# A change to a kernel

A Trainium2 kernel in Tile. Each change is traced through the code before it is run; then its result is given, and at the end why.

## The inputs

From the reference program:

~~~python
D_MODEL = 1024
BATCH = 1
SEQ = 512
DEPTH = 1
CHUNK = 64
Q_BLOCK = 128
EPS = 1e-6
ROPE_THETA = 10000.0
MLA_HEADS = 8
MLA_Q_RANK = 384
MLA_KV_RANK = 256
MLA_NOPE = 64
MLA_ROPE = 32
MLA_V = 64
GLA_HEADS = 4
GLA_DK = 64
GLA_DV = 128
GLA_GATE_RANK = 16
GLA_TAU = 16.0
N_BRANCH = 2
PEER_HEADS = 8
PEER_NKEYS = 128
PEER_HALF = 128
PEER_TOPK = 16
PEER_BLOCK = 128
PEER_EXPERTS = PEER_NKEYS * PEER_NKEYS
IN_SIZES = (MLA_Q_RANK, MLA_KV_RANK, MLA_ROPE, GLA_HEADS * GLA_DK, GLA_HEADS * GLA_DK, GLA_HEADS * GLA_DV, GLA_GATE_RANK, GLA_HEADS * GLA_DV, N_BRANCH * D_MODEL)
IN_WIDTH = sum(IN_SIZES)
kernel_name = 'hybrid_mla_gla_peer_block'
_drawn_inputs = setup_inputs
def setup_inputs(seed: int = 0) -> dict:
    key = jax.random.key(seed)
    ks = jax.random.split(key, 24)
    L, D = DEPTH, D_MODEL
    f32 = jnp.float32
    def nrm(k, shape, fan_in):
        return jax.random.normal(k, shape, f32) * (fan_in ** -0.5)
    def gain(k, shape):
        return 1.0 + 0.01 * jax.random.normal(k, shape, f32)
    x = jax.random.normal(ks[0], (BATCH, SEQ, D), f32)
    offset = jax.random.randint(ks[1], (BATCH, 1), 0, 4096, dtype=jnp.int32)
    positions = offset + jnp.arange(SEQ, dtype=jnp.int32)[None, :]
    return {
        'x': x,
        'positions': positions,
        'g_mix': gain(ks[2], (L, D)),
        'w_in': nrm(ks[3], (L, D, IN_WIDTH), D),
        'g_q_lat': gain(ks[4], (L, MLA_Q_RANK)),
        'w_qb': nrm(ks[5], (L, MLA_Q_RANK, MLA_HEADS * (MLA_NOPE + MLA_ROPE)), MLA_Q_RANK),
        'g_kv_lat': gain(ks[6], (L, MLA_KV_RANK)),
        'w_kvb': nrm(ks[7], (L, MLA_KV_RANK, MLA_HEADS * (MLA_NOPE + MLA_V)), MLA_KV_RANK),
        'w_a2': nrm(ks[8], (L, GLA_GATE_RANK, GLA_HEADS * GLA_DK), GLA_GATE_RANK),
        'b_a2': 0.1 * jax.random.normal(ks[9], (L, GLA_HEADS * GLA_DK), f32),
        'g_gla': gain(ks[10], (L, GLA_HEADS, GLA_DV)),
        'w_branch_a': nrm(ks[11], (L, MLA_HEADS * MLA_V, D), MLA_HEADS * MLA_V),
        'w_branch_b': nrm(ks[12], (L, GLA_HEADS * GLA_DV, D), GLA_HEADS * GLA_DV),
        'w_out': nrm(ks[13], (L, D, D), D),
        'g_ffn': gain(ks[14], (L, D)),
        'w_peer_q': nrm(ks[15], (L, D, PEER_HEADS * 2 * PEER_HALF), D),
        'peer_sub_keys': nrm(ks[16], (L, PEER_HEADS, 2, PEER_NKEYS, PEER_HALF), PEER_HALF),
        'peer_u': nrm(ks[17], (L, PEER_EXPERTS, D), D),
        'peer_v': nrm(ks[18], (L, PEER_EXPERTS, D), PEER_HEADS * PEER_TOPK),
        'g_final': gain(ks[19], (D,)),
    }
def setup_inputs(seed=0):
    import zlib
    import numpy as np
    out = dict(_drawn_inputs(seed))
    spreads = {}
    factors = {'g_mix': 7.426,
     'g_q_lat': 35.08,
     'g_kv_lat': 38.502,
     'b_a2': 3.729,
     'g_gla': 44.556,
     'g_ffn': 64.0,
     'g_final': 32.226}
    for name, (base, spread) in spreads.items():
        noise = np.random.default_rng([zlib.crc32(name.encode()), seed]).standard_normal(out[name].shape)
        drawn = base * np.exp(spread * noise) if base else spread * noise
        out[name] = jnp.asarray(drawn.astype(out[name].dtype))
    for name, factor in factors.items():
        out[name] = (out[name] * factor).astype(out[name].dtype)
    return out
~~~

## The kernel

This version passes the check below. Parts that the changes do not touch are left out, as marked.

~~~python
import math
from contextlib import ExitStack
import numpy as np
import concourse.bass as bass
import concourse.tile as tile
from concourse import mybir
from concourse._compat import with_exitstack
F32 = mybir.dt.float32
F32R = mybir.dt.float32r
BF = mybir.dt.bfloat16
F16 = mybir.dt.float16
I32 = mybir.dt.int32
U32 = mybir.dt.uint32
AF = mybir.ActivationFunctionType
OP = mybir.AluOpType
AX = mybir.AxisListType
PSUM = bass.MemoryType.PSUM
DRAM = bass.MemoryType.DRAM
D = 1024
T = 512
NC_D = D // 128
CHUNK = 64
EPS = 1e-6
QR, KVR, NOPE, ROPE, HV = 384, 256, 64, 32, 64
MH = 8
GH, GDK, GDV, GRANK, TAU = 4, 64, 128, 16, 16.0
PH, NK, TOPK = 8, 128, 16
NEG = -3.0e38
NA = 5
NF = 5
XAT = 120
VH, VL = 4, 3
CB = 4
VB = 4
PSH = ()
P15 = 8
AMID = (13, 15)
G1, GO = 0.125, 0.5
LEAD = 3000.0
GX, LAG = 3, 1
K1, K2 = (1, 3), (2, 7)
XB = 3
WB = 3
NGATE = 10
EARLY = list(range(16 - NGATE, 16))
FILL = (8, 1, 3)
FS, FV = (0, 0, 0, 0), (0, 2, 0, 2)
GT = 128
ND = T - GT
GC = 0.125
GBUF = 4
LEAVE = 8
BEFORE = 3
INV_FREQ = [float.fromhex(s) for s in (
# ... lines 55 to 58 left out
PAIRS = [TOPK // (a + 1) for a in range(TOPK)]
OFFS = [sum(PAIRS[:a]) for a in range(TOPK)]
NCAND = sum(PAIRS)
C_ID, C_IOTA = 0, 128
C_IND, C_INVF, C_SGN, C_STEP = 256, 258, 259, 260
C_GMIX, C_GQ, C_GKV, C_GGLA, C_GFFN = 276, 284, 287, 289, 293
NCONST = 301
def _consts():
    c = np.zeros((128, C_GMIX), np.float32)
    c[:, C_ID:C_ID + 128] = np.eye(128, dtype=np.float32)
    j = np.arange(128)
    c[:, C_IOTA:C_IOTA + 128] = j[None, :]
    c[:, C_IND] = j < CHUNK
    c[:, C_IND + 1] = j >= CHUNK
    c[:, C_INVF] = np.array(INV_FREQ, np.float32)[j % 16]
    c[:, C_SGN] = np.where(j % 32 < 16, -1.0, 1.0)
    c[:, C_STEP:C_STEP + TOPK] = [0] + PAIRS[:-1]
    return c
def _chunk_mask():
    j = np.arange(128)
    return ((j[:, None] > j[None, :]) & (j[:, None] // CHUNK == j[None, :] // CHUNK)).astype(np.float32)
def layout(x, positions, g_mix, w_in, g_q_lat, w_qb, g_kv_lat, w_kvb, w_a2, b_a2, g_gla, w_branch_a,
           w_branch_b, w_out, g_ffn, w_peer_q, peer_sub_keys, peer_u, peer_v, g_final):
    a = {}
    ct = np.ascontiguousarray
    def col(v):
        return ct(v.reshape(-1, 128).T)
# ... lines 86 to 104 left out
    kv = w_kvb[0].reshape(2, 128, MH, 128)
    a["wk"] = ct(kv[..., :64].reshape(2, 128, 4, 128).transpose(1, 2, 0, 3))
    a["wv"] = ct(kv[..., 64:].reshape(2, 128, 512).transpose(1, 0, 2))
    a["wa2"] = np.concatenate([w_a2[0], b_a2], axis=0)
    wa = w_branch_a[0].reshape(4, 128, 8, 128).transpose(2, 1, 0, 3)
    wb = w_branch_b[0].reshape(4, 128, 8, 128).transpose(2, 1, 0, 3)
    a["wab"] = ct(np.concatenate([wa, wb], axis=2))
    a["wo"] = ct(w_out[0].reshape(NC_D, 128, 8, 128).transpose(2, 1, 0, 3))
    a["wpq"] = ct(w_peer_q[0].reshape(NC_D, 128, 16, 128).transpose(2, 1, 0, 3))
    a["keys"] = ct(peer_sub_keys[0].reshape(16, 128, 128).transpose(2, 0, 1))
    a["u"] = ct(peer_u[0].reshape(128, 128, NC_D, 128).transpose(0, 3, 2, 1))
    a["uv"] = np.concatenate([peer_u[0], peer_v[0]], axis=1)
    a["v"] = ct(peer_v[0].reshape(128, 128, D))
    return a
def _free(x):
    n = 1
    for d in list(x.shape)[1:]:
        n *= d
    return n
class Metered:
    def __init__(self, engine, cost):
        self._engine, self._cost, self.ns = engine, cost, 0.0
    def __getattr__(self, name):
        f = getattr(self._engine, name)
        if not callable(f):
            return f
        def call(*args, **kw):
            self.ns += self._cost(name, args, kw)
            return f(*args, **kw)
        return call
def _dve_ns(name, args, kw):
    aps = [x for x in list(args) + list(kw.values()) if hasattr(x, "shape")]
    if not aps or name == "dma_start":
        return 0.0
    n = max(_free(x) for x in aps)
    short = all(x.dtype == F16 for x in aps if _free(x) == n)
    if name in ("tensor_tensor", "tensor_add") and short:
        n /= 2
    if name in ("tensor_scalar", "tensor_copy"):
        n /= 4 if short else 2
    return 110.0 + 1.13 * n
def _pe_ns(name, args, kw):
    if name == "transpose":
        return 112.0
    if name != "matmul":
        return 0.0
    out, w = args[0], args[1]
    n = _free(out)
    if w.dtype == F32:
        return 2 * max(112.0, n / 1.2 + 4)
    if w.dtype == F16:
        return n / 2.4 + 4.0
    return max(107.0, n / 2.4) + 13.0
@with_exitstack
def body(ctx, tc, a, out):
    nc = tc.nc
    pe, act, dve, pool, sp = (Metered(nc.tensor, _pe_ns), nc.scalar, Metered(nc.vector, _dve_ns), nc.gpsimd, nc.sync)
    ctx.enter_context(tc.manual_schedule())
    sb = ctx.enter_context(tc.tile_pool(name="sb", bufs=1))
    dr = ctx.enter_context(tc.tile_pool(name="dr", bufs=1, space=DRAM))
    ps = ctx.enter_context(tc.tile_pool(name="ps", bufs=1, space=PSUM))
    NT = T // 128
    cst = sb.tile([128, NCONST], F32, name="cst")
    ones = sb.tile([128, 128], F32, name="ones")
    ident = cst[:, C_ID:C_ID + 128]
    def cc(i, n=1):
        return cst[:, i:i + n]
    queue, raws, ready = [], {}, {}
    pos_of = {}
    state = {"loaded": 0, "split": 0}
    def want(key, src, n, view):
        pos_of[key] = len(queue)
        queue.append((key, src, n, view))
    def load_one():
        i = state["loaded"]
        if i < len(queue):
            raw = sb.tile([128, 1024], F32, name="raw", bufs=3)
            sp.dma_start(raw[:, :queue[i][2]], queue[i][1])
            raws[i] = raw
            state["loaded"] += 1
    half = []
    lo_home = [pool]
    def split_hi():
        i = state["split"]
        key, _, n, view = queue[i]
        raw = raws.pop(i)
        hi = sb.tile([128, 1024], F32R, name="whi", bufs=WB)
        lo = sb.tile([128, 1024], F32R, name="wlo", bufs=WB)
        act.activation(hi[:, :n], raw[:, :n], AF.Copy)
        half.append((key, n, view, raw, hi, lo))
        state["split"] += 1
    def split_lo(lo_eng=None):
        key, n, view, raw, hi, lo = half.pop(0)
        (lo_eng or lo_home[0]).tensor_tensor(lo[:, :n], raw[:, :n], hi[:, :n], op=OP.subtract)
        ready[key] = (view(hi[:, :n]), view(lo[:, :n]))
        load_one()
    def split_one(lo_eng=None):
        split_hi()
        split_lo(lo_eng)
    later = []
    def run(n=1000):
        for _ in range(n):
            if later:
                later.pop(0)()
    def weights(key):
        while half:
            split_lo()
        while state["split"] < min(pos_of[key] + 2, len(queue)):
            split_one()
        run(1)
        return ready.pop(key)
    def v8(x):
        return x.rearrange("p (c m) -> p c m", m=128)
    def w1(mt):
        want(("w1", mt), a["w1"][mt].rearrange("p c m -> p (c m)"), 1024, v8)
# ... lines 220 to 245 left out
    for e in range(len(AMID), 128):
        want(("u", e), a["u"][e].rearrange("p c m -> p (c m)"), 1024, v8)
    def mm3(out, w, x, first, last):
        pe.matmul(out, w[0], x[0], start=first, stop=False)
        pe.matmul(out, w[0], x[1], start=False, stop=False)
        pe.matmul(out, w[1], x[0], start=False, stop=last)
    def acc(out, ws, xs):
        n = len(ws)
        for i, (w, x) in enumerate(zip(ws, xs)):
            mm3(out, w, x, i == 0, i == n - 1)
    def pairs(hl, n):
        return [(hl[0][:, c], hl[1][:, c]) for c in range(n)]
    def pmm(name="pmm"):
        return ps.tile([128, T], F32, name=name, bufs=4 if name == "pmm" else 2)
    fx = ExitStack()
    fr = fx.enter_context(tc.tile_pool(name="fr", bufs=1))
    tp = [fr, 6]
    def tmp(dt=F32, n=T):
        return tp[0].tile([128, n], dt, name="tmp", bufs=tp[1])
    def split(hi, lo, src, lo_eng=None):
        act.activation(hi, src, AF.Copy)
        (lo_eng or dve).tensor_tensor(lo, src, hi, op=OP.subtract)
    def split_gain(dst, c, src, gain):
        act.activation(dst[0][:, c], src, AF.Copy, scale=gain)
        dve.scalar_tensor_tensor(dst[1][:, c], src, gain, dst[0][:, c], op0=OP.mult, op1=OP.subtract)
    def rstd(sq, n, r, defer=False):
        p = pmm("pst")
        pe.matmul(p, ones, sq, start=True, stop=True)
        ms = tmp()
        dve.tensor_scalar(ms, p, 1.0 / n, EPS, op0=OP.mult, op1=OP.add)
        def first():
            act.activation(r, ms, AF.Ln)
            act.activation(r, r, AF.Exp, scale=-0.5)
        def second():
            u = tmp()
            dve.scalar_tensor_tensor(u, r, -0.5, r, op0=OP.mult, op1=OP.mult)
            dve.tensor_tensor(u, u, ms, op=OP.mult)
            dve.scalar_tensor_tensor(r, u, 1.5, r, op0=OP.add, op1=OP.mult)
# ... lines 284 to 288 left out
    def squares(tiles):
        s = None
        for x in tiles:
            q = tmp()
            act.activation(q, x, AF.Square)
            if s is None:
                s = q
            else:
                dve.tensor_tensor(s, s, q, op=OP.add)
        return s
    xT = fr.tile([128, NC_D, T], F32, name="x16")
# ... lines 300 to 307 left out
    wa2 = fr.tile([GRANK + 1, GH * GDK], F32, name="wa2")
    pool.dma_start(wa2, a["wa2"])
    tri = fr.tile([128, 128], F32, name="tri")
    pool.dma_start(tri, a["tri"])
    pool.memset(ones, 1.0)
    h = [sb.tile([128, NC_D, T], F32R, name="act_hi"), sb.tile([128, NC_D, T], F32R, name="act_lo")]
    hx = pairs(h, NC_D)
    ssx = fr.tile([128, T], F32, name="rB", bufs=2)
# ... lines 316 to 318 left out
    def input_square(c):
        q = tmp() if c else ssx
        act.activation(q, xT[:, c], AF.Square)
        if c:
            dve.tensor_tensor(ssx, ssx, q, op=OP.add)
    later += [lambda c=c: [input_square(2 * c), input_square(2 * c + 1)] for c in range(4)]
    def further(key):
        if not half and state["split"] <= min(pos_of[key] + 2, len(queue) - 1):
            split_hi()
    def proj(key, xs=None, bank="pmm"):
        w = weights(key)
        p = pmm(bank)
        acc(p if key[0] != "u" else p[:, GT:], pairs(w, NC_D), xs or hx)
        if key[0] != "u":
            further(key)
        return p
    qlt = [fr.tile([128, 3, T], F32, name="t1"), fr.tile([128, 2, T], F32, name="t2")]
    ql = [qlt[0][:, i] for i in range(3)] + [qlt[1][:, i] for i in range(2)]
    rX = sb.tile([128, T], F32, name="r2")
    cosT = fr.tile([128, T], F32, name="cosT")
    sinT = fr.tile([128, T], F32, name="sinT")
    def rope_tables():
        pool.dma_start(posi, bass.AP(tensor=a["pos"].tensor, offset=a["pos"].offset, ap=[[0, 128], [1, T]]))
        two_pi = 2.0 * math.pi
        c1 = round(two_pi * 2 ** 9) / 2 ** 9
# ... lines 344 to 348 left out
        dve.tensor_scalar(ang, ang, cc(C_INVF), None, op0=OP.mult)
# ... lines 350 to 358 left out
        dve.tensor_scalar(sinT, ang, cc(C_SGN), None, op0=OP.mult)
        dve.scalar_tensor_tensor(ang, ang, -1.0, ang, op0=OP.mult, op1=OP.max)
        dve.tensor_scalar(cosT, ang, -1.0, math.pi / 2, op0=OP.mult, op1=OP.add)
        def sines():
            act.activation(sinT, sinT, AF.Sin)
            act.activation(cosT, cosT, AF.Sin)
# ... lines 365 to 379 left out
    for tt in range(NT):
        pe.matmul(rc[:, tt:tt + 1], rX[0:1, tt * 128:(tt + 1) * 128], ones[0:1, 0:1], start=True, stop=True)
    rcol = fr.tile([128, NT], F32, name="rcol")
    dve.tensor_copy(rcol, rc[:, :NT])
    lrT = fr.tile([128, T], F32, name="lrT")
# ... lines 385 to 394 left out
    la = sb.tile([128, NT, 256], F32, name="la")
    z = sb.tile([128, NT, 256], F32, name="kd")
    pv = [pmm() for _ in range(NT)]
    pk = [pmm("pk") for _ in range(2)]
    gv = fr.tile([128, NT, 512], F32, name="t6")
    kT = fr.tile([128, MH, T], F32, name="big2")
    for c in range(NC_D):
# ... lines 402 to 404 left out
        for tt in range(NT):
# ... lines 406 to 412 left out
        if c == 2:
            rq = fr.tile([128, T], F32, name="rB", bufs=2)
            rkv = fr.tile([128, T], F32, name="rB", bufs=2)
            qn = [fr.tile([128, 3, T], F32R, name="t3"), fr.tile([128, 3, T], F32R, name="t4")]
            knt = fr.tile([128, 4, T], F32R, name="t5")
            kn = [knt[:, 0:2], knt[:, 2:4]]
            def latent_norm(i):
                d, k, r, gcol = (qn, i, rq, C_GQ + i) if i < 3 else (kn, i - 3, rkv, C_GKV + i - 3)
                t = tmp()
                dve.scalar_tensor_tensor(t, ql[i], cc(gcol), r, op0=OP.mult, op1=OP.mult)
                split(d[0][:, k], d[1][:, k], t, dve)
# ... lines 424 to 433 left out
    for tt in range(NT):
# ... lines 435 to 437 left out
    act.activation(z, z, AF.Exp, scale=-1.0)
    act.activation(z, z, AF.Ln, bias=1.0)
    dve.scalar_tensor_tensor(la, z, -1.0 / TAU, la, op0=OP.mult, op1=OP.add)
    sgq = fr.tile([128, 6, T], F32, name="x16")
    sg, gq = sgq[:, 0:4], sgq[:, 4:6]
    kd = sb.tile([128, NT, 256], F32, name="kd")
    dec = fr.tile([128, 16], F32, name="dec")
# ... lines 445 to 447 left out
    for tt in range(NT):
# ... lines 449 to 456 left out
        for tt in range(NT):
# ... lines 458 to 465 left out
    st = fr.tile([128, 8, 2, 128], F32, name="t2")
    def gla_state(c):
        tt, r = c // 2, (c % 2) * 64
# ... lines 469 to 480 left out
    yb32 = fr.tile([128, 4, T], F32, name="t1")
    gsqs = []
    def gla_out(hd):
        if not gsqs:
            gsqs.append(fr.tile([128, 4, T], F32, name="t3"))
        gsq = gsqs[0]
        hp, s = divmod(hd, 2)
        p = pmm("pk")
        for c in range(8):
            pe.matmul(p[:, c * 64:c * 64 + 64], st[s * 64:s * 64 + 64, c, hp], gq[s * 64:s * 64 + 64, hp, c * 64:c * 64 + 64],
                      start=True, stop=True)
        act.activation(gsq[:, hd], p, AF.Square)
        dve.scalar_tensor_tensor(yb32[:, hd], p, cc(C_GGLA + hd), sg[:, hd], op0=OP.mult, op1=OP.mult)
    rg = {}
    def gla_norm(heads):
        gsq = gsqs[0]
        for hd in heads:
            rg[hd] = fr.tile([128, T], F32, name="rB", bufs=2)
        for hd in heads:
            p = pmm("pst")
            pe.matmul(p, ones, gsq[:, hd], start=True, stop=True)
            dve.tensor_scalar(gsq[:, hd], p, 1.0 / GDV, EPS, op0=OP.mult, op1=OP.add)
        for hd in heads:
            act.activation(rg[hd], gsq[:, hd], AF.Ln)
        for hd in heads:
            act.activation(rg[hd], rg[hd], AF.Exp, scale=-0.5)
    def gla_scale(hd):
        r = rg[hd]
        u = tmp()
        dve.scalar_tensor_tensor(u, r, -0.5, r, op0=OP.mult, op1=OP.mult)
        pool.tensor_tensor(u, u, gsqs[0][:, hd], op=OP.mult)
        later.append(lambda: gla_scaled(hd, u))
    def gla_scaled(hd, u):
        r = rg[hd]
        dve.scalar_tensor_tensor(r, u, 1.5, r, op0=OP.add, op1=OP.mult)
        pool.tensor_tensor(yb32[:, hd], yb32[:, hd], r, op=OP.mult)
    between = [lambda c=c: gla_state(c) for c in range(8)] + [lambda hd=hd: gla_out(hd) for hd in range(4)]
    qT = fr.tile([128, MH, T], F32, name="big1")
# ... lines 519 to 557 left out
    vt = fr.tile([128, NT, 512], F32, name="t7")
    for tt in range(NT):
        ts = slice(tt * 128, (tt + 1) * 128)
# ... lines 561 to 566 left out
    scale = (NOPE + ROPE) ** -0.5
    ya32 = fr.tile([128, 4, T], F32, name="t2")
    both = fr.tile([128, 2 * NT, T], F32, name="x16")
    probs = {}
    po = [None]
    def scores(hd):
        pr = both[:, (hd % 2) * NT:(hd % 2 + 1) * NT]
        st4 = fr.tile([128, 16], F32, name="stat", bufs=3)
# ... lines 575 to 585 left out
    gated = dr.tile([16, 128, T], F32, name="gated")
# ... lines 587 to 603 left out
    def piece(n):
        for _ in range(n):
            next(gates, None)
    def fill(n):
        while half:
            split_lo()
        while gpend:
            i, p = gpend.pop(0)
            t = tmp()
            dve.tensor_tensor(t, p, rX, op=OP.mult)
            sp.dma_start(gated[i], t)
        piece(n)
    scores(0)
    def normalise(hd):
        pr, st4 = probs[hd]
        dve.reciprocal(st4[:, 12:16], st4[:, 8:12])
        for i in range(NT):
            n = (i + 1) * 128
            dve.tensor_scalar(pr[:, i, :n], pr[:, i, :n], st4[:, 12 + i:13 + i], None, op0=OP.mult)
    def values(hd):
        pr, _ = probs.pop(hd)
# ... lines 625 to 627 left out
        pt = fr.tile([128, NT, T], F32, name="t5" if hd % 2 else "t6")
# ... lines 629 to 644 left out
    for hd in range(MH):
# ... lines 646 to 648 left out
        if hd in (0, 2):
# ... lines 650 to 654 left out
        if hd in (1, 3):
            gla_scale(hd - 1)
        fill(FILL[2])
        if hd == 4:
            run()
            yb = [fr.tile([128, 4, T], F32R, name="t3"), fr.tile([128, 4, T], F32R, name="t4")]
# ... lines 661 to 669 left out
    for _ in gates:
        fill(0)
    fill(0)
    ya = [fr.tile([128, 4, T], F32R, name="t5"), fr.tile([128, 4, T], F32R, name="t6")]
    for c in range(4):
        split(ya[0][:, c], ya[1][:, c], ya32[:, c], dve)
    mg = [fr.tile([128, NC_D, T], F32R, name="big1"), fr.tile([128, NC_D, T], F32R, name="big2")]
    x2 = fr.tile([128, NC_D, T], F32, name="x16")
    sp.dma_start(x2, a["xT"])
    gin = {}
    def gate_load(i):
        if i in EARLY:
            gin[i] = tmp()
            sp.dma_start(gin[i], gated[i])
# ... lines 684 to 707 left out
    h2 = [[fr.tile([128, 4, T], F32R, name=n) for n in ("t3", "t4")], [fr.tile([128, 4, T], F32R, name=n) for n in ("t5", "t6")]]
    h2x = [(h2[0][c // 4][:, c % 4], h2[1][c // 4][:, c % 4]) for c in range(NC_D)]
    ss = fr.tile([128, T], F32, name="rB", bufs=2)
    mgx = pairs(mg, NC_D)
    for mt in range(8):
        p = proj(("wo", mt), mgx)
        dve.tensor_tensor(x2[:, mt], x2[:, mt], p, op=OP.add)
        act.activation(h2x[mt][0], x2[:, mt], AF.Copy, scale=cc(C_GFFN + mt))
        dve.scalar_tensor_tensor(h2x[mt][1], x2[:, mt], cc(C_GFFN + mt), h2x[mt][0], op0=OP.mult, op1=OP.subtract)
        if mt == 0:
            act.activation(ss, x2[:, mt], AF.Square)
        else:
            q = tmp()
            act.activation(q, x2[:, mt], AF.Square)
            dve.tensor_tensor(ss, ss, q, op=OP.add)
    r2 = sb.tile([128, T], F32, name="r2")
    hn = [sb.tile([128, NC_D, T], F32R, name="act_hi"), sb.tile([128, NC_D, T], F32R, name="act_lo")]
    h2d = [(hn[0][:, c, GT:], hn[1][:, c, GT:]) for c in range(NC_D)]
    def normed(c):
        q = tmp()
        dve.scalar_tensor_tensor(q[:, GT:], x2[:, c, GT:], cc(C_GFFN + c), r2[:, GT:], op0=OP.mult, op1=OP.mult)
        split(h2d[c][0], h2d[c][1], q[:, GT:], pool)
    x2d = dr.tile([128, NC_D, ND], F32, name="x2d")
    sp.dma_start(x2d, x2[:, :, GT:])
    srt = sb.tile([128, NT, 16, TOPK], F32, name="la")
    idx = sb.tile([128, NT, 16, TOPK], U32, name="kd")
    keys = fr.tile([128, 16, 128], F32, name="t7")
    sp.dma_start(keys, a["keys"])
    qq = {}
    def product_keys(mt):
        sc = pmm("pk")
        q = qq.pop(mt)
        for tt in range(NT):
            ts = slice(tt * 128, (tt + 1) * 128)
            pe.matmul(sc[:, ts], q[:, ts], keys[:, mt], start=True, stop=True)
        for tt in range(NT):
# ... lines 744 to 751 left out
    hd = dr.tile([2, 128, D], F32, name="hd")
    ht = [fr.tile([128, D], F32, name=n) for n in ("t2", "big2")]
    dg = fr.tile([128, NC_D, 128], F32, name="t1")
    for c in range(NC_D):
        pool.tensor_tensor(dg[:, c], ident, cc(C_GFFN + c).to_broadcast([128, 128]), op=OP.mult)
    r2c = sb.tile([128, NT], F32, name="r2c")
    def columns_of():
        rc = pmm("pst")
        for tt in range(NT):
            pe.matmul(rc[:, tt:tt + 1], r2[0:1, tt * 128:(tt + 1) * 128], ones[0:1, 0:1], start=True, stop=True)
        act.activation(r2c, rc[:, :NT], AF.Copy)
    def rows_of(i):
        ph = pmm("pst")
        for c in range(4):
            pe.matmul(ph[:, c * 128:(c + 1) * 128], x2[:, 4 * i + c, :GT], dg[:, 4 * i + c], start=True, stop=True)
        act.activation(ht[0][:, i * 512:(i + 1) * 512], ph, AF.Copy, scale=r2c[:, 0:1])
        if i:
            sp.dma_start(hd[0], ht[0])
    def plain_rows_of(i):
        ph = pmm("pst")
        for c in range(4):
            pe.transpose(ph[:, c * 128:(c + 1) * 128], x2[:, 4 * i + c, :GT], ident)
        act.activation(ht[1][:, i * 512:(i + 1) * 512], ph, AF.Copy)
        if i:
            sp.dma_start(hd[1], ht[1])
    aside = [columns_of] + [lambda i=i: rows_of(i) for i in range(2)] + [lambda i=i: plain_rows_of(i) for i in range(2)]
    ups = iter(range(128))
    pend = []
    def up():
        e = next(ups, None)
        if e is not None:
            pend.append((e, proj(("u", e), h2d, "pk")))
    def pieces():
        while True:
            e = next(ups, None)
            if e is None:
                return
            while half:
                split_lo()
            while ("u", e) not in ready:
                split_one()
            w = ready.pop(("u", e))
            p = pmm()
            for c, (x, y) in enumerate(zip(pairs(w, NC_D), h2d)):
                mm3(p[:, GT:], x, y, c == 0, c == NC_D - 1)
                if c == NC_D - 1:
                    pend.append((e, p))
                yield e, c
    todo = pieces()
    left = [128]
    def some(n):
        for _ in range(n):
            if left[0]:
                e, c = next(todo)
                if c == 2 and state["split"] <= pos_of["u", e] + 2:
                    split_hi()
                if c == NC_D - 1:
                    left[0] -= 1
    place = []
    NB = [128]
    gad = dr.tile([NB[0], 128, ND], F32, name="gad")
    def up_out(keep=0):
        while len(pend) > keep:
            e, p = pend.pop(0)
            if not place:
                g = tmp(n=ND)
            elif e < NB[0]:
                g = place[0].tile([128, ND], F32, name="gx", bufs=GX)
            else:
                g = ga[e] = dn.tile([128, ND], F32, name="gf", bufs=NF)
            act.activation(g, p[:, GT:], AF.Gelu)
            if e < NB[0]:
                act.dma_start(gad[e], g)
    for mt in range(16):
        if mt in AMID:
            some(NC_D)
            up_out()
        p = proj(("wpq", mt), h2x)
        if 3 <= mt < 3 + NC_D:
            normed(mt - 3)
        if mt > 2 and aside:
            aside.pop(0)()
        if mt == 0:
            rstd(ss, D, r2, defer=True)
# ... lines 836 to 843 left out
    for _ in range(2):
# ... lines 845 to 850 left out
    for tt in range(NT):
        dve.tensor_scalar(srt[:, tt], srt[:, tt], r2c[:, tt:tt + 1], None, op0=OP.mult)
    fx.close()
    pa = ax.enter_context(tc.tile_pool(name="pa", bufs=1))
    place.append(pa)
    gp = pa
    hrep, gout = (gp.tile([128, D], F32, name=n) for n in ("hrep", "gout"))
    sp.dma_start(hrep, hd[0])
    sp.dma_start(gout, hd[1])
    gidx = gp.tile([128, 128], I32, name="gidx")
    ggat = gp.tile([128, 128], F32, name="ggat")
    gact = gp.tile([128, 128], F32, name="gact")
    gsteps = [129]
    def gather():
        rows = {}
        def fetch(n):
            if n < 128:
                rows[n] = gp.tile([128, 2 * D], F32, name="rows", bufs=GBUF)
                pool.indirect_dma_start(out=rows[n], out_offset=None, in_=a["uv"],
                                        in_offset=bass.IndirectOffsetOnAxis(ap=gidx[:, n:n + 1], axis=0))
        for n in range(GBUF - 2):
            fetch(n)
        yield
        for n in range(129):
            gsteps[0] -= 1
            if n < 128:
                fetch(n + GBUF - 2)
                r, g = rows[n][:, :D], gact[:, n:n + 1]
                dve.scalar_tensor_tensor(r, r, 1.0, hrep, op0=OP.mult, op1=OP.mult, accum_out=g)
                act.activation(g, g, AF.Gelu)
                act.activation(g, g, AF.Copy, scale=ggat[:, n:n + 1])
            if n:
                dve.scalar_tensor_tensor(gout, rows.pop(n - 1)[:, D:], gact[:, n - 1:n], gout, op0=OP.mult, op1=OP.add)
            yield
    gathering = gather()
    owed = [0.0]
    def gathered(n):
        owed[0] += n
        while owed[0] >= 1.0:
            owed[0] -= 1.0
            next(gathering, None)
    rx = ExitStack()
    pr = rx.enter_context(tc.tile_pool(name="pr", bufs=1))
    NS = PH * TOPK
    i1T, i2T, gh, gl = [pr.tile([128, ND], F16, name=n) for n in ("i1T", "i2T", "gh", "gl")]
    TB = 32
    EG = 4
    gd = dr.tile([128 // EG, 128, T // TB, EG * TB], F32, name="gd")
    GS = 2.0 ** 15
    def route(tt):
        s4 = srt[:, tt].rearrange("p (h s) k -> p h s k", s=2)
        fi = pr.tile([128, 16, TOPK], F16, name="fi")
        dve.tensor_copy(fi, idx[:, tt])
        fi = fi.rearrange("p (h s) k -> p h s k", s=2)
        kx = pr.tile([128, 3, TOPK, PH, TOPK], F16, name="kx")
        d1 = pr.tile([128, PH, TOPK], F16, name="d1")
        dve.tensor_copy(d1[:, :, 0:1], fi[:, :, 0, 0:1])
        dve.tensor_tensor(d1[:, :, 1:], fi[:, :, 0, 1:], fi[:, :, 0, :15], op=OP.subtract)
        spread_k = [128, TOPK, PH, TOPK]
        cand = pr.tile([128, PH, NCAND], F32, name="cand")
# ... lines 911 to 916 left out
        best = pr.tile([128, PH, TOPK], F32, name="best")
        pos = pr.tile([128, PH, TOPK], U32, name="pos")
        ge = pr.tile([128, TOPK, NS], F16, name="ge")
# ... lines 920 to 939 left out
        g = pr.tile([128, PH, TOPK], F32, name="gate")
        sm = pr.tile([128, 2, PH], F32, name="gsum")
        dve.tensor_tensor(g, best, best[:, :, 0:1].to_broadcast([128, PH, TOPK]), op=OP.subtract)
        act.activation(g, g, AF.Exp)
        pf = pr.tile([128, NS], F16, name="pf")
# ... lines 945 to 947 left out
        e1 = pr.tile([128, NS], F32, name="e1")
        e2 = pr.tile([128, NS], F32, name="e2")
        cb = pr.tile([128, NS], F16, name="cb")
# ... lines 951 to 972 left out
        while n > 1:
            dve.tensor_tensor(m2[:, :n], m2[:, :n], m2[:, n:2 * n], op=OP.add)
            n //= 2
        yield
        dve.tensor_tensor(e2, m2[:, 0], m2[:, 1], op=OP.add)
        for _ in range(6):
            yield
        if tt == 0:
            dve.scalar_tensor_tensor(e1, e1, float(NK), e2, op0=OP.mult, op1=OP.add)
            dve.tensor_copy(gidx, e1)
            dve.tensor_copy(ggat, g.rearrange("p h k -> p (h k)"))
            return
        ts = slice(tt * 128 - GT, (tt + 1) * 128 - GT)
        p = pmm()
        for i, x in enumerate((e1, e2, g.rearrange("p h k -> p (h k)"))):
            pe.transpose(p[:, i * 128:(i + 1) * 128], x, ident)
        act.activation(i1T[:, ts], p[:, :128], AF.Copy)
        act.activation(i2T[:, ts], p[:, 128:256], AF.Copy)
        act.activation(gh[:, ts], p[:, 256:384], AF.Copy, scale=GS)
        dve.scalar_tensor_tensor(gl[:, ts], p[:, 256:384], GS, gh[:, ts], op0=OP.mult, op1=OP.subtract)
    SPT = TB // 8
    gst, hot = {}, {}
    def onehot(o):
        full = [128, 4, 128, 2]
        it = iota[:, None].to_broadcast(full)
        t0 = 8 * o - GT
        def col(x):
            return x[:, t0:t0 + 8].rearrange("p (g t) -> p g t", t=2)[:, :, None, :].to_broadcast(full)
        e1, e2, eh, el = [pr.tile([128, 4, 128, 2], F16, name=n, bufs=b) for n, b in (("x1", XB), ("x2", 1), ("xh", XB), ("xl", XB))]
        dve.tensor_tensor(e2, it, col(i2T), op=OP.is_equal)
        (pool if o % 4 in PSH else dve).tensor_tensor(el, e2, col(gl), op=OP.mult)
        dve.tensor_tensor(eh, e2, col(gh), op=OP.mult)
        dve.tensor_tensor(e1, it, col(i1T), op=OP.is_equal)
        hot[o] = e1, eh, el
    def spread(o):
        tb, k = divmod(o, SPT)
        if k == 0:
            gst[tb] = pr.tile([128, 128, TB], F32, name="gs", bufs=2)
        gs = gst[tb]
        e1, eh, el = hot.pop(o)
        for q in range(2):
            p = ps.tile([128, 4, 128], F32, name="pst" if q else "pk", bufs=2)
            for i in range(4):
                g, t = 2 * q + i // 2, i % 2
                pe.matmul(p[:, i], eh[:, g, :, t], e1[:, g, :, t], start=True, stop=False)
                pe.matmul(p[:, i], el[:, g, :, t], e1[:, g, :, t], start=False, stop=True)
            act.activation(gs[:, :, 8 * k + 4 * q:8 * k + 4 * q + 4], p.rearrange("p t i -> p i t"), AF.Copy,
                           scale=1.0 / GS)
        if k == SPT - 1:
            parts = 4 if tb == T // TB - 1 else 1
            n = 128 // parts
            for i in range(parts):
                act.dma_start(gd[i * n // EG:(i + 1) * n // EG, :, tb].rearrange("g p x -> p g x"),
                              gs[:, i * n:(i + 1) * n].rearrange("p (g j) t -> p g (j t)", j=EG))
    up_out()
    split_hi()
    iota = pr.tile([128, 128, 2], F16, name="iota")
    act.activation(iota, cc(C_IOTA, 128)[:, :, None].to_broadcast([128, 128, 2]), AF.Copy)
    step = pr.tile([128, TOPK, NS], F16, name="step")
    act.activation(step, cc(C_STEP, TOPK)[:, :, None].to_broadcast([128, TOPK, NS]), AF.Copy)
    begun = pe.ns - LEAD, dve.ns
    def fill():
        while left[0] and pe.ns - begun[0] < dve.ns - begun[1]:
            some(1)
            while half:
                split_lo()
            up_out(LAG)
    for tt in range(GT // 128 + 1):
        for _ in route(tt):
            if tt:
                gathered(G1)
            fill()
    rt, due = None, 0.0
    O0, NO = GT // 8, T // 8
    for o in range(O0, NO + 1):
        if o < NO:
            if o == O0 or o % 16 == 0:
                for _ in rt or ():
                    fill()
                rt = route(o // 16 + 1) if o // 16 + 1 < NT else None
                rate = 24.0 / (min(16, 16 - o % 16) - 1)
            onehot(o)
            fill()
            due += rate
            while due >= 1.0:
                due -= 1.0
                if rt and next(rt, 1):
                    rt = None
                fill()
        if o > O0:
            spread(o - 1)
        gathered(GO)
        fill()
    rx.close()
    dn = ax.enter_context(tc.tile_pool(name="dn", bufs=1))
    NG = 128 // EG
    NTB = ND // TB
    NBK = ND // 128
    ga = {}
    vst, vraw, gts, cs = {}, {}, {}, {}
    rest = -(128 - left[0] + LEAVE) % EG
    NB[0] = 128 - left[0] + LEAVE + rest
# ... lines 1075 to 1087 left out
    def v_load(queue=sp):
        n = vpos[0]
        if n < 128:
            vraw[n] = dn.tile([128, D], F32, name="vraw", bufs=VB)
            queue.dma_start(vraw[n], a["v"][order[n]])
            vpos[0] += 1
    def v_hi(n):
        if n < 128:
            hi = dn.tile([128, D], F32R, name="vhi", bufs=VH)
            act.activation(hi, vraw[n], AF.Copy)
            vst[n] = hi, None
    def v_lo(n):
        if n < 128:
            lo = dn.tile([128, D], F32R, name="vlo", bufs=VL)
            dve.tensor_tensor(lo, vraw.pop(n), vst[n][0], op=OP.subtract)
            vst[n] = vst[n][0], lo
            v_load()
    def g_load(n, queue=sp):
        if n < NG:
            gts[n] = dn.tile([128, NTB, EG, TB], F32, name="gt", bufs=2)
            queue.dma_start(gts[n], gd[seq[n], :, GT // TB:].rearrange("p b (j t) -> p b j t", j=EG))
    def weigh(n):
        if n < 128:
            e = order[n]
            x3 = ga[e].rearrange("p (b t) -> p b t", t=TB)
            dve.tensor_tensor(x3, x3, gts[n // EG][:, :, n % EG], op=OP.mult)
            if n % EG == EG - 1:
                g_load(n // EG + 2)
    def c_hi(n):
        if n < 128:
            hi = dn.tile([128, ND], F32R, name="chi", bufs=CB)
            act.activation(hi, ga[order[n]], AF.Copy)
            cs[n] = hi, None
    def c_lo(n):
        if n < 128:
            lo = dn.tile([128, ND], F32R, name="clo", bufs=VL)
            dve.tensor_tensor(lo, ga.pop(order[n]), cs[n][0], op=OP.subtract)
            cs[n] = cs[n][0], lo
            used.add(order[n])
    def refill(queue=sp):
        while made[0] < len(kept) and (made[0] < NA or kept[made[0] - NA] in used):
            e = kept[made[0]]
            ga[e] = dn.tile([128, ND], F32, name="ga", bufs=NA)
            queue.dma_start(ga[e], gad[e])
            made[0] += 1
    def ups_due(n):
        wanted = sum(e >= NB[0] for e in order[:n])
        k = 0
        while made[1] + k < len(fresh) and (made[1] + k < NF or fresh[made[1] + k - NF] in used) and (
                k < 1 or made[1] + k < wanted):
            k += 1
        return k
    def trail(n):
        while left[0] > n:
            some(NC_D)
            while half:
                split_lo()
            gathered(GC)
            up_out()
    sums = {}
    def products(n, b, d):
        hi, lo = (x[:, b * 128:(b + 1) * 128] for x in cs[n])
        vh, vl = (x[:, d * 512:(d + 1) * 512] for x in vst[n])
        if n == 0:
            sums[b, d] = pmm("pmm" if b < 2 else "pst")
        p = sums[b, d]
        pe.matmul(p, hi, vh, start=n == 0, stop=False, skip_group_check=True)
        pe.matmul(p, lo, vh, start=False, stop=False, skip_group_check=True)
        pe.matmul(p, hi, vl, start=False, stop=n == 127, skip_group_check=True)
    def down(n):
        for b in range(NBK):
            for d in range(2):
                products(n, b, d)
    trail(LEAVE + rest - 1)
    for _ in range(VB):
# ... lines 1163 to 1178 left out
    for _ in range(2):
# ... lines 1180 to 1183 left out
    fin = dn.tile([128, 4, 8], F32, name="fin")
    def finish(row, halves):
        f = fin[:, row]
        o = gp.tile([128, 2 * D], F32, name="rows", bufs=GBUF)[:, :D]
# ... lines 1188 to 1201 left out
    ENDS = 2
    AHEAD = 8
    for n in range(128 - ENDS):
# ... lines 1205 to 1216 left out
        if n == XAT:
            x2v = [sb.tile([128, 1024], F32, name="raw", bufs=3).rearrange("p (c t) -> p c t", t=128) for _ in range(NBK)]
            for b in range(NBK):
                sp.dma_start(x2v[b], x2d[:, :, b * 128:(b + 1) * 128])
        if n == XAT + 3:
            gfin = dn.tile([128, D], F32, name="vraw", bufs=VB)
# ... lines 1223 to 1230 left out
    for _ in gathering:
# ... lines 1232 to 1242 left out
_INS = ['x', 'positions', 'g_mix', 'w_in', 'g_q_lat', 'w_qb', 'g_kv_lat', 'w_kvb', 'w_a2', 'b_a2', 'g_gla', 'w_branch_a',
        'w_branch_b', 'w_out', 'g_ffn', 'w_peer_q', 'peer_sub_keys', 'peer_u', 'peer_v', 'g_final']
def kernel(**inputs):
# ... lines 1246 to 1249 left out
    aps = {n: nc.dram_tensor(f"in_{n}", v.shape, mybir.dt.from_np(v.dtype), kind="ExternalInput").ap()
           for n, v in arrays.items()}
    out = nc.dram_tensor("out_t", (T, D), F32, kind="ExternalOutput").ap()
# ... lines 1253 to 1258 left out
~~~

## The check

Each version is built for the chip and then run in the instruction-level simulator with its race detector on. The run must end, and the outputs must be finite and agree with the reference within bounds. A version can fail by a data race, a semaphore race, a deadlock, NaN or inf, wrong values, a read of memory that it has not written, or a refusal by the build. The simulator fills memory that was never written with NaN and refuses most reads of bytes that still belong to an earlier tile. Tile gives a tile its slot at its first write; tiles of one tag take their slots in the order in which the code first writes them, while other ready work may be reordered; a deadlock over slots is found when the kernel is built.

## Change 1, to the kernel above

~~~diff
--- before.py
+++ after.py
@@ -35,7 +35,7 @@
 PSH = ()
 P15 = 8
 AMID = (13, 15)
-G1, GO = 0.125, 0.5
+GO = 0.9
 LEAD = 3000.0
 GX, LAG = 3, 1
 K1, K2 = (1, 3), (2, 7)
@@ -47,6 +47,8 @@
 FS, FV = (0, 0, 0, 0), (0, 2, 0, 2)
 GT = 128
 ND = T - GT
+GU = 32
+GD = GT + GU
 GC = 0.125
 GBUF = 4
 LEAVE = 8
@@ -113,6 +115,7 @@
     a["wpq"] = ct(w_peer_q[0].reshape(NC_D, 128, 16, 128).transpose(2, 1, 0, 3))
     a["keys"] = ct(peer_sub_keys[0].reshape(16, 128, 128).transpose(2, 0, 1))
     a["u"] = ct(peer_u[0].reshape(128, 128, NC_D, 128).transpose(0, 3, 2, 1))
+    a["ur"] = ct(peer_u[0])
     a["uv"] = np.concatenate([peer_u[0], peer_v[0]], axis=1)
     a["v"] = ct(peer_v[0].reshape(128, 128, D))
     return a
@@ -328,7 +331,7 @@
     def proj(key, xs=None, bank="pmm"):
         w = weights(key)
         p = pmm(bank)
-        acc(p if key[0] != "u" else p[:, GT:], pairs(w, NC_D), xs or hx)
+        acc(p if key[0] != "u" else p[:, GD:], pairs(w, NC_D), xs or hx)
         if key[0] != "u":
             further(key)
         return p
@@ -722,11 +725,11 @@
             dve.tensor_tensor(ss, ss, q, op=OP.add)
     r2 = sb.tile([128, T], F32, name="r2")
     hn = [sb.tile([128, NC_D, T], F32R, name="act_hi"), sb.tile([128, NC_D, T], F32R, name="act_lo")]
-    h2d = [(hn[0][:, c, GT:], hn[1][:, c, GT:]) for c in range(NC_D)]
+    h2d = [(hn[0][:, c, GD:], hn[1][:, c, GD:]) for c in range(NC_D)]
     def normed(c):
         q = tmp()
-        dve.scalar_tensor_tensor(q[:, GT:], x2[:, c, GT:], cc(C_GFFN + c), r2[:, GT:], op0=OP.mult, op1=OP.mult)
-        split(h2d[c][0], h2d[c][1], q[:, GT:], pool)
+        dve.scalar_tensor_tensor(q[:, GD:], x2[:, c, GD:], cc(C_GFFN + c), r2[:, GD:], op0=OP.mult, op1=OP.mult)
+        split(h2d[c][0], h2d[c][1], q[:, GD:], pool)
     x2d = dr.tile([128, NC_D, ND], F32, name="x2d")
     sp.dma_start(x2d, x2[:, :, GT:])
     srt = sb.tile([128, NT, 16, TOPK], F32, name="la")
@@ -774,7 +777,19 @@
         act.activation(ht[1][:, i * 512:(i + 1) * 512], ph, AF.Copy)
         if i:
             sp.dma_start(hd[1], ht[1])
-    aside = [columns_of] + [lambda i=i: rows_of(i) for i in range(2)] + [lambda i=i: plain_rows_of(i) for i in range(2)]
+    hu = dr.tile([GU, D], F32, name="hu")
+    hut = []
+    def u_rows_of(i):
+        if not i:
+            hut.append(fr.tile([128, D], F32, name="t2"))
+        ph = pmm("pst")
+        for c in range(4):
+            pe.matmul(ph[0:GU, c * 128:(c + 1) * 128], x2[:, 4 * i + c, GT:GD], dg[:, 4 * i + c], start=True, stop=True)
+        act.activation(hut[0][0:GU, i * 512:(i + 1) * 512], ph[0:GU], AF.Copy, scale=r2c[0:GU, 1:2])
+        if i:
+            sp.dma_start(hu, hut[0][0:GU])
+    aside = [columns_of] + [lambda i=i: rows_of(i) for i in range(2)] + [lambda i=i: plain_rows_of(i) for i in range(2)] \
+        + [lambda i=i: u_rows_of(i) for i in range(2)]
     ups = iter(range(128))
     pend = []
     def up():
@@ -793,7 +808,7 @@
             w = ready.pop(("u", e))
             p = pmm()
             for c, (x, y) in enumerate(zip(pairs(w, NC_D), h2d)):
-                mm3(p[:, GT:], x, y, c == 0, c == NC_D - 1)
+                mm3(p[:, GD:], x, y, c == 0, c == NC_D - 1)
                 if c == NC_D - 1:
                     pend.append((e, p))
                 yield e, c
@@ -809,7 +824,7 @@
                     left[0] -= 1
     place = []
     NB = [128]
-    gad = dr.tile([NB[0], 128, ND], F32, name="gad")
+    gad = dr.tile([NB[0], 128, ND - GU], F32, name="gad")
     def up_out(keep=0):
         while len(pend) > keep:
             e, p = pend.pop(0)
@@ -819,9 +834,9 @@
                 g = place[0].tile([128, ND], F32, name="gx", bufs=GX)
             else:
                 g = ga[e] = dn.tile([128, ND], F32, name="gf", bufs=NF)
-            act.activation(g, p[:, GT:], AF.Gelu)
+            act.activation(g[:, GU:], p[:, GD:], AF.Gelu)
             if e < NB[0]:
-                act.dma_start(gad[e], g)
+                act.dma_start(gad[e], g[:, GU:])
     for mt in range(16):
         if mt in AMID:
             some(NC_D)
@@ -856,12 +871,46 @@
     gp = pa
     hrep, gout = (gp.tile([128, D], F32, name=n) for n in ("hrep", "gout"))
     sp.dma_start(hrep, hd[0])
-    sp.dma_start(gout, hd[1])
+    for i in range(4):
+        sp.dma_start(gout[i * GU:(i + 1) * GU], hu)
     gidx = gp.tile([128, 128], I32, name="gidx")
     ggat = gp.tile([128, 128], F32, name="ggat")
     gact = gp.tile([128, 128], F32, name="gact")
-    gsteps = [129]
+    gsteps = [GU // 2 + 129]
+    def gather_u():
+        rows = {}
+        def fetch(n):
+            if n < GU // 2:
+                rows[n] = gp.tile([128, 2 * D], F32, name="rows", bufs=GBUF)
+                for i in range(2):
+                    pool.indirect_dma_start(out=rows[n][:, i * D:(i + 1) * D], out_offset=None, in_=a["ur"],
+                                            in_offset=bass.IndirectOffsetOnAxis(ap=ulist[0][:, 2 * n + i:2 * n + i + 1], axis=0))
+        for n in range(GBUF - 1):
+            fetch(n)
+        yield
+        for n in range(GU // 2):
+            gsteps[0] -= 1
+            r = rows.pop(n)
+            for i in range(2):
+                x = r[:, i * D:(i + 1) * D]
+                dve.scalar_tensor_tensor(x, x, 1.0, gout, op0=OP.mult, op1=OP.mult, accum_out=ulist[1][:, 2 * n + i:2 * n + i + 1])
+            fetch(n + GBUF - 1)
+            yield
+        _, ua, gu, au = ulist
+        act.activation(ua, ua, AF.Gelu)
+        for i in range(4):
+            pool.dma_start(au[0:GU, i * GU:(i + 1) * GU], ua[i * GU:(i + 1) * GU])
+        pool.dma_start(gout, hd[1])
+        yield
+        yield
+        dve.tensor_tensor(gu[0:GU], gu[0:GU], au[0:GU], op=OP.mult)
+        yield
+        p = pmm()
+        pe.transpose(p[:, 0:GU], gu[0:GU], ident[0:GU, 0:GU])
+        act.activation(gh[:, 0:GU], p[:, 0:GU], AF.Copy, scale=GS)
+        dve.scalar_tensor_tensor(gl[:, 0:GU], p[:, 0:GU], GS, gh[:, 0:GU], op0=OP.mult, op1=OP.subtract)
     def gather():
+        yield from gather_u()
         rows = {}
         def fetch(n):
             if n < 128:
@@ -897,6 +946,8 @@
     EG = 4
     gd = dr.tile([128 // EG, 128, T // TB, EG * TB], F32, name="gd")
     GS = 2.0 ** 15
+    ulist = [pr.tile([128, 128 // 4], I32, name="uidx"), pr.tile([128, 128 // 4], F32, name="uact"),
+             pr.tile([128, 128], F32, name="ugat"), pr.tile([128, 128], F32, name="uall")]
     def route(tt):
         s4 = srt[:, tt].rearrange("p (h s) k -> p h s k", s=2)
         fi = pr.tile([128, 16, TOPK], F16, name="fi")
@@ -982,14 +1033,25 @@
             dve.tensor_copy(gidx, e1)
             dve.tensor_copy(ggat, g.rearrange("p h k -> p (h k)"))
             return
+        u = 0
+        if tt == 1:
+            u = GU
+            x, xi = (y.rearrange("p h k -> p (h k)")[0:GU] for y in (best, pos))
+            xi = xi.bitcast(I32)
+            dve.scalar_tensor_tensor(x, e1[0:GU], float(NK), e2[0:GU], op0=OP.mult, op1=OP.add)
+            dve.tensor_copy(xi, x)
+            dve.tensor_copy(ulist[2][0:GU], g.rearrange("p h k -> p (h k)")[0:GU])
+            for i in range(4):
+                pool.dma_start(ulist[0][i * GU:(i + 1) * GU], xi[:, i * GU:(i + 1) * GU])
         ts = slice(tt * 128 - GT, (tt + 1) * 128 - GT)
+        tg = slice(tt * 128 - GT + u, (tt + 1) * 128 - GT)
         p = pmm()
         for i, x in enumerate((e1, e2, g.rearrange("p h k -> p (h k)"))):
             pe.transpose(p[:, i * 128:(i + 1) * 128], x, ident)
         act.activation(i1T[:, ts], p[:, :128], AF.Copy)
         act.activation(i2T[:, ts], p[:, 128:256], AF.Copy)
-        act.activation(gh[:, ts], p[:, 256:384], AF.Copy, scale=GS)
-        dve.scalar_tensor_tensor(gl[:, ts], p[:, 256:384], GS, gh[:, ts], op0=OP.mult, op1=OP.subtract)
+        act.activation(gh[:, tg], p[:, 256 + u:384], AF.Copy, scale=GS)
+        dve.scalar_tensor_tensor(gl[:, tg], p[:, 256 + u:384], GS, gh[:, tg], op0=OP.mult, op1=OP.subtract)
     SPT = TB // 8
     gst, hot = {}, {}
     def onehot(o):
@@ -1019,7 +1081,7 @@
             act.activation(gs[:, :, 8 * k + 4 * q:8 * k + 4 * q + 4], p.rearrange("p t i -> p i t"), AF.Copy,
                            scale=1.0 / GS)
         if k == SPT - 1:
-            parts = 4 if tb == T // TB - 1 else 1
+            parts = 4 if tb == GT // TB else 1
             n = 128 // parts
             for i in range(parts):
                 act.dma_start(gd[i * n // EG:(i + 1) * n // EG, :, tb].rearrange("g p x -> p g x"),
@@ -1039,18 +1101,18 @@
             up_out(LAG)
     for tt in range(GT // 128 + 1):
         for _ in route(tt):
-            if tt:
-                gathered(G1)
             fill()
     rt, due = None, 0.0
-    O0, NO = GT // 8, T // 8
-    for o in range(O0, NO + 1):
-        if o < NO:
-            if o == O0 or o % 16 == 0:
+    turn = list(range(GD // 8, T // 8)) + list(range(GT // 8, GD // 8))
+    for i, o in enumerate(turn + [None]):
+        if o is not None:
+            if o >= GD // 8 and (i == 0 or o % 16 == 0):
                 for _ in rt or ():
                     fill()
                 rt = route(o // 16 + 1) if o // 16 + 1 < NT else None
                 rate = 24.0 / (min(16, 16 - o % 16) - 1)
+            if o == GT // 8:
+                assert gsteps[0] < 128
             onehot(o)
             fill()
             due += rate
@@ -1059,8 +1121,8 @@
                 if rt and next(rt, 1):
                     rt = None
                 fill()
-        if o > O0:
-            spread(o - 1)
+        if i:
+            spread(turn[i - 1])
         gathered(GO)
         fill()
     rx.close()
@@ -1109,8 +1171,9 @@
     def weigh(n):
         if n < 128:
             e = order[n]
-            x3 = ga[e].rearrange("p (b t) -> p b t", t=TB)
-            dve.tensor_tensor(x3, x3, gts[n // EG][:, :, n % EG], op=OP.mult)
+            x3 = ga[e][:, GU:].rearrange("p (b t) -> p b t", t=TB)
+            act.activation(ga[e][:, :GU], gts[n // EG][:, 0, n % EG], AF.Copy)
+            dve.tensor_tensor(x3, x3, gts[n // EG][:, GU // TB:, n % EG], op=OP.mult)
             if n % EG == EG - 1:
                 g_load(n // EG + 2)
     def c_hi(n):
@@ -1128,7 +1191,7 @@
         while made[0] < len(kept) and (made[0] < NA or kept[made[0] - NA] in used):
             e = kept[made[0]]
             ga[e] = dn.tile([128, ND], F32, name="ga", bufs=NA)
-            queue.dma_start(ga[e], gad[e])
+            queue.dma_start(ga[e][:, GU:], gad[e])
             made[0] += 1
     def ups_due(n):
         wanted = sum(e >= NB[0] for e in order[:n])
~~~

### Trace

1. Hunks in order.
- G1 goes, GO becomes 0.9; GU = 32, GD = 160.
- `layout` adds `ur`, the 16384 x 1024 table of peer_u.
- `proj`, `h2d`, `normed`, `pieces` and `up_out` narrow from columns 128.. to 160..; `gad` narrows to 352 columns.
- `u_rows_of` adds DRAM tile `hu` [32, 1024] and a new `t2` tile.
- `gout` first holds four copies of `hu`; `gather_u` runs before `gather`; `gsteps` starts at 145.
- `ulist` adds uidx, uact, ugat and uall in `pr`.
- `route(1)` fills `ulist[0]` and `ulist[2]`, and writes gh/gl only from column 32.
- The octet loop follows `turn`: 20..63, then 16..19. The four-part store moves to tb = 4.
- `weigh` copies block 0 of `gts` into `ga[:, :GU]`; `refill` loads `ga[:, GU:]`.

2. Narrowed up-projection. `p[:, GD:]` is 352 columns and h2d is 352 columns, so the shapes agree. `hn[..., 128:160]` is now unwritten; is it read? Its printed readers all go through `h2d`, which starts at GD. The store `act.dma_start(gad[e], g[:, GU:])` moves 352 columns of a 384-column tile, all written by the Gelu line. No unwritten byte is read.

3. `u_rows_of`. `aside` has 7 entries, and mt 3..15 gives 13 pops, so all run. The new `t2` tile follows `rows_of(1)`, which holds the last read of `ht[0]` (`sp.dma_start(hd[0], ht[0])`), and its first write comes later in code, so the tag turns over in order. The matmul has a [128, 32] stationary operand and writes 32 partitions, 128 columns at a time, within one bank. `r2c[0:GU, 1:2]` holds tokens 128..159, and `columns_of` fills it first. `dg` carries g_ffn. So `hu` holds x2 * g_ffn * rstd for 32 tokens, the scaling `normed` gives.

4. Index lists. For tt = 1, `x = e1*128 + e2` goes to the storage of `best`, then as int32 to that of `pos`. Are e1 and e2 spoiled before the transposes? No, the result goes elsewhere, unlike tt = 0. The four DMAs put slots 32i..32i+31 on partitions 32i..32i+31, filling all of uidx. Both are tile accesses, so Tile orders reuse by `route(2)`. `ulist[2][0:GU]` is written here also. `gathered` is first called after both `route(0)` and `route(1)` have been exhausted, so writer precedes reader.

5. `gather_u` by trips. Start: fetch 0, 1, 2. n = 0 reads rows 0, then fetches 3; n = 8 fetches 11; n = 12 fetches 15; n = 13..15 fetch nothing. At most four `rows` tiles are involved, matching GBUF. Columns 2n+i cover 0..31 of uact. The DMAs into `au[0:GU, 32i..]` are [32, 32] on both sides and fill 128 columns. The reload `pool.dma_start(gout, hd[1])` follows the last dot product in code; Tile sees the overlap on `gout`. The later sum in `gather` starts from it.

6. Does gh column 0..31 exist before octet 16? Advances: 1 prefetches, 2..17 run n = 0..15 (gsteps 129), 18 and 19 stop after Gelu/DMA and at the next yield, 20 multiplies, 21 writes gh/gl and enters `gather`, 22 makes gsteps 128. Forty-four octets come first: 44 * 0.9 = 39.6, so 39 advances. The 39th leaves gsteps at 111, so `assert gsteps[0] < 128` holds. Octet 16 reads `t0 = 0`, already written.

7. o = 20 starts route(2) with rate 24/11; by o = 32 it is exhausted, and o = 32 starts route(3); by o = 48 that is exhausted. The wrapped octets 16..19 cannot satisfy `o >= 20`. Blocks run tb = 5..15, then 4, each with k = 0..3. `gs` is complete at every store, including the four-part one.

8. `weigh`. `gts[..][:, 0, j]` is [128, 32] and goes to `ga[:, :32]`; the rest is 11 blocks against `gts[:, 1:]`. Every column is then written before `c_hi` reads all 384. The first block must hold gate times activation, which `gu*au` is meant to supply.

9. What range does that product have? The destination is `gh`, F16, written by `act.activation(gh[:, 0:GU], p[:, 0:GU], AF.Copy, scale=GS)` with `GS = 2.0 ** 15`. F16 ends at 65504, so values must stay below about 2.0. Before, the value was the gate alone. The printed part of `route` takes `exp(best - best[0])`, and the normalisation is partly left out; gates of at most 1 give 32768, which fits. Now it is gate * Gelu(u . h).

10. Size of u . h. `g_ffn` is multiplied by 64, so h has RMS near 64. peer_u has variance 1/1024, so a dot product over 1024 terms has deviation near 64. Gelu keeps the positive half: tens are usual, above 100 common. Softmax over 16 candidates puts at least 1/16 on the first; product-key scores also carry the factor 64, so gaps are wide and the top gate is often near 1. A gate of 0.5 with Gelu 50 gives 25, times 32768 is 819200, over twelve times the limit. With 32 tokens and 8 heads there are 256 top gates, so many exceed it.

11. Does anything clamp or rescale first? `ua` goes through Gelu, a DMA, `tensor_tensor` with `gu`, a transpose in fp32 and the Copy with GS. No printed line lowers the value. The conversion yields inf; then `gl = p*GS - gh` is minus inf. In `onehot`, `eh = e2 * col(gh)` multiplies 0 by inf for every non-matching key, giving NaN, and `spread` matmuls it into `gs`. The Trainium skill does not say whether the F16 write saturates; saturation would instead give badly wrong coefficients.

12. Remaining places. `ulist` adds 128 + 128 + 512 + 512 = 1280 bytes per partition, and the full total cannot be formed. The transpose's identity is 32 x 32, fitting its 32-partition input. GpSimd touches no PSUM in the new lines. Each dot product's SBUF tensors start at partition 0.

13. Weighing. Ordering, slots, shapes and coverage close by steps 2 to 8. The F16 range of `gh[:, 0:GU]` does not depend on schedule and should be exceeded by these inputs. The forecast is inf followed by NaN, met when `gather_u` ends; finite wrong values are the lesser possibility.

Verdict before the run: it produces NaN or inf (chance of passing: 4 in 100).

### Result

The version produced NaN or inf.

~~~text
NonfiniteError: gh_4232 has 168 nonfinite elements, 4.1015625%
~~~

## Trying a fix

Steps 9 to 11 found this fault. `gh_4232` is the F16 tile written at `gh[:, 0:GU]`: 168 nonfinite elements at 4.1015625% make a total of 4096, which is 128 x 32. A repair needs a smaller scale there, matched in `spread`.

~~~diff
--- before.py
+++ after.py
@@ -908,6 +908,6 @@
         p = pmm()
         pe.transpose(p[:, 0:GU], gu[0:GU], ident[0:GU, 0:GU])
-        act.activation(gh[:, 0:GU], p[:, 0:GU], AF.Copy, scale=GS)
-        dve.scalar_tensor_tensor(gl[:, 0:GU], p[:, 0:GU], GS, gh[:, 0:GU], op0=OP.mult, op1=OP.subtract)
+        act.activation(gh[:, 0:GU], p[:, 0:GU], AF.Copy, scale=GSU)
+        dve.scalar_tensor_tensor(gl[:, 0:GU], p[:, 0:GU], GSU, gh[:, 0:GU], op0=OP.mult, op1=OP.subtract)
     def gather():
         yield from gather_u()
@@ -946,5 +946,5 @@
     EG = 4
     gd = dr.tile([128 // EG, 128, T // TB, EG * TB], F32, name="gd")
-    GS = 2.0 ** 15
+    GS, GSU = 2.0 ** 15, 2.0 ** 6
     ulist = [pr.tile([128, 128 // 4], I32, name="uidx"), pr.tile([128, 128 // 4], F32, name="uact"),
              pr.tile([128, 128], F32, name="ugat"), pr.tile([128, 128], F32, name="uall")]
@@ -1080,5 +1080,5 @@
                 pe.matmul(p[:, i], el[:, g, :, t], e1[:, g, :, t], start=False, stop=True)
             act.activation(gs[:, :, 8 * k + 4 * q:8 * k + 4 * q + 4], p.rearrange("p t i -> p i t"), AF.Copy,
-                           scale=1.0 / GS)
+                           scale=1.0 / (GSU if o < GD // 8 else GS))
         if k == SPT - 1:
             parts = 4 if tb == GT // TB else 1
~~~

With a factor of 64 the F16 limit becomes about 1023, some sixteen deviations of `u . h`, so gate times Gelu fits. Octets 16 to 19 hold exactly columns 0..31, and `spread` divides them by the same factor. The high and low halves keep the relative precision; only tiny products lose some. No tile or instruction is added. The remaining risk is a later fault in the copied block or the reordered octets that the early stop hid. Chance of passing: 85 in 100.

The patched version passed the check.

The run confirms that the smaller scale, undone in `spread` for octets 16 to 19, removes the overflow and keeps the outputs within bounds; the patched version was not run on a chip. What it gives up is absolute precision of tiny products. That the products stay below the limit of about 1023 rests on the spread of these inputs: a row near unit norm against h of norm near 2048 could exceed it.

## Why change 1 failed

The deciding rule is F16's largest value, 65504, against the code's `GS = 2.0 ** 15`: together they leave room only up to about 2. Before the change `gh` held the gate alone, and the activation stayed in fp32 `ga` until `weigh` multiplied the two. Whether an F16 write overflows or saturates, it cannot hold products in the tens at that scale, so a chip would be harmed too (not run).

The trace in hindsight. The forecast was right. Steps 9 and 10 decided it: the F16 range under `GS`, then the size of the product. Recounted: 65504/32768 is about 2, 0.5 x 50 x 32768 = 819200, which is 12.5 times the limit, and 32 x 8 = 256 top gates; 168 overflows is in keeping with that. Step 6 also recounts: 39 advances leave `gsteps` at 111. The first message settles step 11's doubt for the simulator: the write goes nonfinite rather than saturating. Step 9 rested partly on the normalisation left out of `route`, though the overflow needs only the new factor. The patched version passed with the order, slots and copied block of the change untouched, which agrees with steps 2 to 8.

To carry over. When a change routes a new quantity through a scaled F16 split made for a bounded one, recompute its largest value from the input factors and multiply by the scale before trusting the tile.
